# A change to a kernel

A Trainium2 kernel in raw Bass for eight cores. Each change is traced through the code before it is run; then its result is given, and at the end why.

## The inputs

From the reference program:

~~~python
D_MODEL = 1024
BATCH = 8
SEQ = 2048
DEPTH = 1
PLE_DIM = 256
D_FF = 2816
CONV_CH = 512
CONV_K = 3
SSM_WIDTH = 512
SSM_GROUP = 16
SSM_GROUPS = SSM_WIDTH // SSM_GROUP
SSM_STATE = 64
ALPHA = (2.0 * DEPTH) ** 0.25
BETA = (8.0 * DEPTH) ** -0.25
LN_EPS = 1e-5
IN_COLS = 3 * CONV_CH + SSM_WIDTH + 2 * D_MODEL
def setup_inputs(seed: int = 0) -> dict:
    key = jax.random.key(seed)
    ks = jax.random.split(key, 40)
    f32 = jnp.float32
    nrm = lambda k, shape, s: (jax.random.normal(k, shape, f32) * s)
    L = DEPTH
    def gain(k):
        return 1.0 + nrm(k, (L, D_MODEL), 0.01)
    def bias(k, n=D_MODEL):
        return nrm(k, (L, n), 0.01)
    n_idx = jnp.arange(SSM_STATE, dtype=f32)
    lam_re = -0.5 + nrm(ks[20], (L, SSM_GROUPS, SSM_STATE), 0.01)
    lam_im = math.pi * n_idx[None, None, :] + nrm(ks[21], (L, SSM_GROUPS, SSM_STATE), 0.01)
    log_step = jax.random.uniform(ks[22], (L, SSM_GROUPS), f32,
                                  math.log(0.001), math.log(0.1))
    return {
        "x": jax.random.normal(ks[0], (BATCH, SEQ, D_MODEL), f32),
        "p": jax.random.normal(ks[1], (DEPTH, BATCH, SEQ, PLE_DIM), f32),
        "ffn1_w_in": nrm(ks[2], (L, D_MODEL, 2 * D_FF), D_MODEL ** -0.5),
        "ffn1_w_out": nrm(ks[3], (L, D_FF, D_MODEL), BETA * D_FF ** -0.5),
        "ln1_g": gain(ks[4]),
        "ln1_b": bias(ks[5]),
        "mix_w_in": nrm(ks[6], (L, D_MODEL, IN_COLS), D_MODEL ** -0.5),
        "conv_w": nrm(ks[7], (L, CONV_K, CONV_CH), CONV_K ** -0.5),
        "conv_b": bias(ks[8], CONV_CH),
        "conv_w_out": nrm(ks[9], (L, CONV_CH, D_MODEL), BETA * CONV_CH ** -0.5),
        "ssm_lam_re": lam_re,
        "ssm_lam_im": lam_im,
        "ssm_log_step": log_step,
        "ssm_b_re": nrm(ks[23], (L, SSM_GROUPS, SSM_STATE, SSM_GROUP), (2.0 * SSM_GROUP) ** -0.5),
        "ssm_b_im": nrm(ks[24], (L, SSM_GROUPS, SSM_STATE, SSM_GROUP), (2.0 * SSM_GROUP) ** -0.5),
        "ssm_c_re": nrm(ks[25], (L, SSM_GROUPS, SSM_GROUP, SSM_STATE), (2.0 * SSM_STATE) ** -0.5),
        "ssm_c_im": nrm(ks[26], (L, SSM_GROUPS, SSM_GROUP, SSM_STATE), (2.0 * SSM_STATE) ** -0.5),
        "ssm_d": nrm(ks[27], (L, SSM_GROUPS, SSM_GROUP), 1.0),
        "ssm_w_glu": nrm(ks[28], (L, SSM_WIDTH, 2 * D_MODEL), BETA * SSM_WIDTH ** -0.5),
        "mix_w_out": nrm(ks[29], (L, D_MODEL, D_MODEL), BETA * D_MODEL ** -0.5),
        "ln2_g": gain(ks[10]),
        "ln2_b": bias(ks[11]),
        "ffn2_w_in": nrm(ks[12], (L, D_MODEL, 2 * D_FF), D_MODEL ** -0.5),
        "ffn2_w_out": nrm(ks[13], (L, D_FF, D_MODEL), BETA * D_FF ** -0.5),
        "ln3_g": gain(ks[14]),
        "ln3_b": bias(ks[15]),
        "ple_w_in": nrm(ks[16], (L, PLE_DIM, D_MODEL), BETA * PLE_DIM ** -0.5),
        "ple_w_gate": nrm(ks[17], (L, D_MODEL, D_MODEL), D_MODEL ** -0.5),
        "ln4_g": gain(ks[18]),
        "ln4_b": bias(ks[19]),
    }
~~~

## The kernel

This version passes the check below. Parts that the changes do not touch are left out, as marked.

~~~python
import math
from contextlib import ExitStack
import numpy as np
import concourse.bass as bass
import concourse.mybir as mybir
from concourse.bass_utils import run_bass_kernel_spmd
F32 = mybir.dt.float32
BF16 = mybir.dt.bfloat16
U8 = mybir.dt.uint8
AF = mybir.ActivationFunctionType
ALU = mybir.AluOpType
D = 1024
SEQ = 2048
DFF = 2816
NF = DFF // 128
NJ = NF // 2
PLE = 256
# ... lines 18 to 27 stand in the diff
KB = 1024
def chunk_of(k):
    return [i for i, (a, b) in enumerate(WCH) if a <= k < b][0]
def mixer_order():
    def cc(ct):
        return [("cc", ct, th) for th in range(2)]
    def cb(ct):
        return [("cb", ct, th) for th in range(2)]
    def gx(ft):
        return [("gx", ft, th) for th in range(2)]
    def gc(ft):
        return [("gc", ft, th) for th in range(2)]
    def su(a, b):
        return [("su", s) for s in range(a, b)]
    def half(th):
# ... lines 43 to 67 stand in the diff
            if s > 0:
# ... lines 69 to 81 stand in the diff
        embed_at = {3: (0,), 4: (1,), 5: (2, 3), 6: (4,), 7: (5, 6)}
        for s in range(8):
            out.append(("o", m, 1, s))
            if s > 0:
# ... lines 86 to 92 stand in the diff
def banks_of_uses():
    out, last, seen, b = {}, {}, [0] * 8, 0
    for k in psum_order():
        n = 1 if k[0] in ONE_BANK or k[0] == "gc" and k[2] < PRE else 2
        if b + n > 8:
            b = 0
        out[k] = (b, seen[b], [p for p in {last[i]: 0 for i in range(b, b + n) if i in last}])
        seen[b] += 1
        last.update((i, k) for i in range(b, b + n))
        b = (b + n) % 8
    return out
BANKS = banks_of_uses()
def weight_order():
    out = []
    for m in range(2):
# ... lines 108 to 112 left out
        out += [(("cc", m, 0), c), (("su", m), a), (("cb", m), b), (("cc", m, 1), c)]
        out += [(("gc", m, 0), a), (("gc", m, 1), c), (("gc", m, 2), b), (("gc", m, 3), a)]
        out += [(("gs", m, 1), b), (("gs", m, 0), a), (("gs", m, 2), c), (("gs", m, 3), b)]
        out += [(("f", m, 1, j), (a, b, c)[j % 3]) for j in range(NJ)]
        out += [(("pg", m, 0), c), (("pg", m, 1), b)]
# ... lines 118 to 122 left out
def last_use_of_weights(key):
# ... lines 124 to 127 left out
    if key[0] == "su":
        return ("su", key[1], 7)
    if key[0] == "cb":
        return ("cb", key[1], 3, 1)
    if key[0] == "gc":
        return ("gc", key[1], 2 * key[2] + 1, 1)
    if key[0] == "gs":
        return ("ga", key[1], 2 * key[2] + 1, 1)
    return ("pg", key[1], 7)
LN_SEQ = [{"o": (k[1], 2 * k[-2]), "mo": (k[1], 1), "pe": (k[1], 3)}[k[0]] + (k[-1],)
          for k in psum_order() if k[0] in ("o", "mo", "pe")]
LN_N = {k: i for i, k in enumerate(LN_SEQ)}
def tile_no(m, ln, s):
    return LN_N[m, ln, s]
def build_program():
# ... lines 143 to 145 left out
        return nc.dram_tensor(name, list(shape), F32, kind="ExternalInput").ap()
# ... lines 147 to 150 left out
    wo_d = [din("ffn%d_w_out" % i, (128, NF, D)) for i in (1, 2)]
    lng_d = [din("ln%d_g" % i, (1, D)) for i in range(1, 5)]
    lnb_d = [din("ln%d_b" % i, (1, D)) for i in range(1, 5)]
# ... lines 154 to 167 left out
    OFF = {}
# ... lines 169 to 185 left out
    def misc(shape, dtype=F32):
        nonlocal mo
        n = 1
        for s in shape:
            n *= s
        v = view(mo, dtype, shape)
        mo = (mo + n * (4 if dtype == F32 else 2) + 63) // 64 * 64
        return v
# ... lines 194 to 197 left out
    H = view(R1o, BF16, [NF, 1024])
    WOUT = view(R2o, BF16, [NF, 1024])
    WS = [view(OFF["R3"] + 8 * KB * i, BF16, [4096]) for i in range(3)] + [view(R2o + 36 * KB, BF16, [4096])]
    WS8 = [w.rearrange("p (k c) -> p k c", k=8) for w in WS]
    TOEP = view(OFF["S5C"], BF16, [32, 128])
    PT = view(OFF["S5C"] + 8 * KB, BF16, [32, 2, 64])
    QB = view(OFF["S5C"] + 16 * KB, BF16, [16, 2, 128])
    CSP = view(OFF["S5C"], F32, [2, 16, 129])
    IDF = misc([128])
    IDB = misc([128], BF16)
    XBo = mo
    MASK4 = misc([512])
    PWR = misc([2, 16, 8])
    mo = max(mo, XBo + 4 * KB)
    XB = [view(XBo + 2 * KB * i, BF16, [1024]) for i in range(2)]
    CW = misc([4, 4])
    VH = misc([2, 4, 2])
    SC = misc([16, 2])
    RHO = misc([16])
    P128 = misc([2, 16])
    CT = misc([2, 16, 2])
    DSK = misc([32])
    LNS = [misc([6]) for _ in range(2)]
    HALFPI = misc([1])
    ZZ1o = mo
    SM = misc([22, 16])
    PW = misc([2, 16, 9])
    mo = ZZ1o + 4160
    TO = mo
    TMPA = [misc([512]) for _ in range(2)]
    EPS4 = misc([1])
# ... lines 229 to 234 stand in the diff
    QN = view(OFF["X"] + 16 * KB, F32, [16, 2, 128])
    PNB = view(OFF["X"] + 16 * KB, BF16, [16, 2, 128])
    TMASK = view(OFF["X"] + 24 * KB, F32, [2, 4, 128])
    TA = view(R2o, F32, [16, 128])
    (LR, LI, LS, DT, AA, TH, MAG, ZR, ZI, T1, T2, T3, T4,
     AR, DEN, WR, WI, ER, NI, IR, II) = [SM[:, i, :] for i in range(21)]
    CS = view(R1o, F32, [2, 16, 128])
    SU4 = view(R1o + 16 * KB, BF16, [32, 8, 16])
    UT = view(R1o + 24 * KB, BF16, [32, 128])
    V = view(R1o + 32 * KB, F32, [16, 2, 128])
    TR = [view(R1o + 48 * KB + 4 * KB * i, F32, [4, 2, 128]) for i in range(2)]
    SBF = view(R1o + 56 * KB, BF16, [16, 2, 128])
# ... lines 247 to 256 left out
    HF = view(R1o, F32, [NF, 512])
    WPI, PTT = [H[:, 6:22, 128 * i:128 * i + 128].rearrange("p (k a) c -> p k a c", k=2) for i in range(2)]
    GB4 = [HF[:, 6:22, 64 * i:64 * i + 64] for i in (2, 3)]
    EEp = [view(ZZ1o, F32, [16, 64]), HF[:, 6:22, 256:320]]
# ... lines 261 to 263 left out
    PSALL = es.enter_context(nc.psum_tensor("psall", [128, 4096], F32))
    def bank(key, h=0):
        b = BANKS[key][0] + h
        return PSALL[:, 512 * b:512 * b + 512]
    def pair(key):
        b = BANKS[key][0]
        return PSALL[:, 512 * b:512 * b + 1024]
# ... lines 271 to 304 left out
    s_sbf = sem("sbf_done")
    s_silu = sem("silu_done")
    s_sig = sem("sigmoid_done")
    s_conv = sem("conv_done")
    s_z0 = sem("conv_first_term")
    def full(eng, key):
        eng.wait_ge(s_full, PSN[key] + 1)
    def free(ins, key):
        ins.then_inc(s_free[BANKS[key][0]], 1)
    def wait_freed(eng, key):
        eng.wait_ge(s_free[BANKS[key][0]], BANKS[key][1] + 1)
    x_v = x_d.rearrange("(m c s) d -> m c s d", m=2, s=8)
# ... lines 317 to 323 stand in the diff
        sp.wait_ge(s_pw, 1)
        sp.dma_start(out=cs_d, in_=CSP[:, :, :, 0:128]).then_inc(s_cs[0], 16)
        for m in range(2):
            for ln in range(3):
                if ln == 1:
                    if m == 0:
                        sp.wait_ge(s_cs[0], 16)
                    full(sp, ("o", m, 0, 7))
                    sp.dma_start(out=CS, in_=cs_d).then_inc(s_cs[1], 16)
                if ln == 1:
                    sp.wait_ge(s_tm, 16 * m + 4)
                elif ln == 2:
                    sp.wait_ge(s_y, tile_no(m, 1, 7) + 1)
                elif m == 1:
                    sp.wait_ge(s_y, tile_no(0, 2, 7) + 1)
                else:
                    sp.wait_ge(s_ptdv, 2)
                sp.dma_start(out=GB[:, 0, :], in_=lng_d[ln][0].partition_broadcast(128)).then_inc(s_gb, 16)
                sp.dma_start(out=GB[:, 1, :], in_=lnb_d[ln][0].partition_broadcast(128)).then_inc(s_gb, 16)
                if ln == 0:
                    if m == 0:
                        wait_freed(sp, ("tp", 3))
                    else:
                        full(sp, ("f", 1, 0, 8, 0))
                    for s in range(8):
                        if m == 1:
                            sp.wait_ge(s_out[s], 16)
                        sp.dma_start(out=X[:, s, :], in_=x_v[m, :, s, :]).then_inc(s_x[s], 16)
            for i, src in enumerate((lng_d[3], lnb_d[3])):
                full(sp, ("o", m, 1, 2 + i))
                sp.dma_start(out=GB4[i], in_=src[0].partition_broadcast(128).rearrange("p (a b) -> p a b", a=16)
                             ).then_inc(s_gb4, 16)
            for s in range(8):
                a = 0
                if m == 1 and s == 7:
                    a = 512
                    sp.wait_ge(s_last, 1)
                    sp.dma_start(out=o_v[m, :, s, 0:a], in_=X[:, s, 0:a]).then_inc(s_out[s], 16)
                sp.wait_ge(s_y, tile_no(m, 3, s) + 1)
                sp.dma_start(out=o_v[m, :, s, a:1024], in_=X[:, s, a:1024]).then_inc(s_out[s], 16)
        for s in range(8):
            sp.wait_ge(s_out[s], 32 if s < 7 else 48)
    def pool_program(pool):
        def load_f(m, st, j, halves=(0, 1)):
# ... lines 368 to 374 left out
        def load(key, src):
# ... lines 376 to 378 left out
            n = 3072 if key[0] == "gc" else 4096
            pool.dma_start(out=WS[i][:, 0:n], in_=src).then_inc(s_ws[i], 16)
# ... lines 381 to 383 left out
        def load_xt(m, th, a=0, b=512):
            pool.dma_start(out=XT[:, :, th * 512 + a:th * 512 + b],
                           in_=xt_d[m, th].rearrange("p (k c) -> p k c", k=8)[:, :, a:b]).then_inc(s_xt[th], 16)
        def rstd(m, ln, s):
            n = tile_no(m, ln, s)
# ... lines 389 to 392 left out
        for h, s_half in enumerate((s_xt[0], s_xt_k)):
# ... lines 394 to 405 left out
        for m in range(2):
            for st in range(2):
# ... lines 408 to 422 left out
                if st == 0:
                    load(("cc", m, 0), mcc_d[0])
                    load(("su", m), msu_d)
# ... lines 426 to 429 left out
                    for q in range(4):
                        load(("gc", m, q), mgc_d[q])
                    load(("gs", m, 1), mgs_d[1])
                    load(("gs", m, 0), mgs_d[0])
                    pool.wait_ge(s_sbf, 4 * m + 4)
# ... lines 435 to 441 left out
            for hf in range(2):
                load(("pg", m, hf), pwg_d[hf])
            if m == 0:
                load_f(1, 0, 0)
            for _, ln, s in [k for k in LN_SEQ if k[0] == m and k[1] >= 2]:
                if ln == 2 and s == 0:
                    full(pool, ("o", m, 1, 0))
                    pool.dma_start(out=WPI, in_=pwi_d.rearrange("p (k a c) -> p k a c", k=2, a=8)).then_inc(s_wpi, 16)
                if ln == 2 and s == 1:
                    full(pool, ("o", m, 1, 1))
                    pool.dma_start(out=PTT, in_=pt_d[m].rearrange("p (k a c) -> p k a c", k=2, a=8)).then_inc(s_p, 16)
                if m == 0 and ln == 2 and s == 7:
                    full(pool, ("o", 0, 1, 7))
                    load_f(1, 0, 1)
                if m == 0 and ln == 3 and s == 3:
                    full(pool, ("pg", 0, 3))
                    load_xt(1, 0)
                if m == 0 and ln == 3 and s == 6:
                    full(pool, ("pg", 0, 6))
                    load_xt(1, 1, 0, 384)
                if m == 0 and ln == 3 and s == 7:
                    full(pool, ("pg", 0, 7))
# ... lines 464 to 466 left out
                rstd(m, ln, s)
    def pe_program(pe):
# ... lines 469 to 477 left out
        def transposes(m, ln, s):
            key = ("t", m, ln, s)
            pe.wait_ge(s_xb, 24 * m + 8 * (ln - 1) + s + 1)
            take(key)
            psb = bank(key).bitcast(BF16)
# ... lines 483 to 485 left out
        def ffn_unit(m, st, f, th):
# ... lines 487 to 497 left out
            for h in range(2):
                for k in range(8):
                    if (m, st, f, th, h, k) == (0, 0, 0, 0, 0, 4):
                        pe.wait_ge(s_xt_k, 16)
                    ins = pe.matmul(bank(key, h), lhsT=w[:, k, 128 * h:128 * h + 128], rhs=XT[:, k, th * 512:(th + 1) * 512],
                                    start=k == 0, stop=k == 7)
            ins.then_inc(s_full, 1)
        def ffn_out(m, st, s):
            key = ("o", m, st, s)
            take(key)
            for h in range(2):
                for k in range(NF):
# ... lines 510 to 513 left out
                    ins = pe.matmul(bank(key, h), lhsT=H[:, k, s * 128:(s + 1) * 128],
                                    rhs=WOUT[:, k, h * 512:(h + 1) * 512], start=k == 0, stop=k == NF - 1)
            ins.then_inc(s_full, 1)
        def tables_pt(q):
# ... lines 518 to 522 left out
            for i in range(8):
                gp, ri = 4 * q + i // 2, i % 2
                ins = pe.transpose(pair(("pt", q))[:, i * 128:(i + 1) * 128], PN[:, gp, ri, :], IDF)
            ins.then_inc(s_full, 1)
        def tables_tp(q):
# ... lines 528 to 530 left out
            for par in range(2):
                sl = slice(par * 64, (par + 1) * 64)
                for gpl in range(4):
                    gp = 4 * q + gpl
                    for ri in range(2):
                        ins = pe.matmul(bank(("tp", q), par)[:, gpl * 128:(gpl + 1) * 128], lhsT=PNB[sl, gp, ri, :],
                                        rhs=QB[sl, gp, ri, :], start=ri == 0, stop=ri == 1)
            ins.then_inc(s_full, 1)
        def mixer_use(m, key):
            kind, full_key = key[0], (key[0], m) + key[1:]
            b0 = bank(full_key, 0)
            b1 = bank(full_key, 1) if kind not in ONE_BANK and not (kind == "gc" and key[1] < PRE) else b0
            if kind == "su":
                s = key[1]
                w = WS8[weights(("su", m))]
# ... lines 546 to 550 left out
            elif kind == "cc":
# ... lines 552 to 557 left out
                for h in range(2):
                    c0 = 256 * h + (ct % 2) * 128
                    for k in range(8):
                        ins = pe.matmul(bank(full_key, h), lhsT=w[:, k, c0:c0 + 128],
# ... lines 562 to 569 left out
            elif kind == "ut":
                q = key[1]
                if q == 0:
                    for s in range(4, 8):
                        wait_freed(pe, ("su", m, s))
# ... lines 575 to 579 left out
            elif kind == "e":
# ... lines 581 to 583 left out
                for gpl in range(4):
                    for par in range(2):
                        g = 2 * (4 * q + gpl) + par
                        for ri in range(2):
                            c0 = gpl * 256 + ri * 128
                            ins = pe.matmul(pair(full_key)[par * 64:(par + 1) * 64, c0:c0 + 128],
                                            lhsT=PT[:, g, ri, :], rhs=UT[:, g, :], start=True, stop=True)
            elif kind == "gx":
                ft, th = key[1:]
                w = WS[weights(("gc", m, ft // 2))][:, 1536 * (ft % 2):1536 * (ft % 2) + 1024]
# ... lines 594 to 598 left out
            elif kind == "gc":
                ft, th = key[1:]
                hs = slice(th * 512, (th + 1) * 512)
                w = WS[weights(("gc", m, ft // 2))][:, 1536 * (ft % 2):1536 * (ft % 2) + 1536]
                wgc = w[:, 0:1024].rearrange("p (k c) -> p k c", k=8)
                wco = w[:, 1024:1536].rearrange("p (k c) -> p k c", k=4)
                if ft == 0 and th == 0:
                    for i in range(4):
                        wait_freed(pe, ("cb", m, 2 + i // 2, i % 2))
                take(full_key)
                if ft >= PRE:
                    for k in range(8):
                        pe.matmul(b0, lhsT=wgc[:, k, :], rhs=XT[:, k, hs], start=k == 0, stop=k == 7)
                for k in range(4):
# ... lines 613 to 630 stand in the diff
                take(full_key)
                psb = b0.bitcast(BF16)
                for t in range(8):
                    ins = pe.transpose(psb[:, t * 128:(t + 1) * 128], STM[:, t, kt * 128:(kt + 1) * 128], IDB)
            elif kind == "gs":
                ft, th = key[1:]
                hs = slice(th * 512, (th + 1) * 512)
                w = WS[weights(("gs", m, ft // 2))][:, 2048 * (ft % 2):2048 * (ft % 2) + 2048]
                wgs = w[:, 0:1024].rearrange("p (k c) -> p k c", k=8)
                wgb = w[:, 1536:2048].rearrange("p (k c) -> p k c", k=4)
                take(full_key)
                for k in range(8):
                    pe.matmul(b0, lhsT=wgs[:, k, :], rhs=XT[:, k, hs], start=k == 0, stop=k == 7)
                if (ft, th) == MERGE[0]:
                    for kt in range(4):
                        wait_freed(pe, ("st", m, kt))
                for k in range(4):
                    ins = pe.matmul(b1, lhsT=wgb[:, k, :], rhs=ST_[:, k, hs], start=k == 0, stop=k == 3)
            else:
                ft, th = key[1:]
                hs = slice(th * 512, (th + 1) * 512)
# ... lines 652 to 657 left out
        def mix_out(m, s):
# ... lines 659 to 664 left out
            for h in range(2):
                for k in range(8):
                    ins = pe.matmul(bank(key, h), lhsT=MG[:, k, s * 128:(s + 1) * 128],
                                    rhs=WMO[:, k, h * 512:(h + 1) * 512], start=k == 0, stop=k == 7)
            ins.then_inc(s_full, 1)
        def gate(m, s):
            key = ("pg", m, s)
            sl = [weights(("pg", m, 0)), weights(("pg", m, 1))]
            wait_freed(pe, ("t", m, 3, s))
            take(key)
            for hf in range(2):
                for k in range(8):
                    ins = pe.matmul(bank(key, hf), lhsT=XT[:, k, s * 128:(s + 1) * 128],
                                    rhs=WS8[sl[hf]][:, k, :], start=k == 0, stop=k == 7)
            ins.then_inc(s_full, 1)
        def embed(m, s):
            key = ("pe", m, s)
            if s == 0:
                pe.wait_ge(s_p, 16 * (m + 1))
                pe.wait_ge(s_wpi, 16 * (m + 1))
            take(key)
            for hf in range(2):
                for kt in range(2):
                    ins = pe.matmul(bank(key, hf).rearrange("p (a c) -> p a c", a=4), lhsT=PTT[:, kt, s, :],
                                    rhs=WPI[:, kt, 4 * hf:4 * hf + 4, :], start=kt == 0, stop=kt == 1)
            ins.then_inc(s_full, 1)
        for key in psum_order():
# ... lines 692 to 704 left out
            elif kind == "pg":
                gate(*key[1:])
            elif kind == "pe":
                embed(*key[1:])
            else:
                mixer_use(key[1], (kind,) + key[2:])
    def act_program(act):
        def evac_t(m, ln, s):
            key = ("t", m, ln, s)
            full(act, key)
            free(act.activation(out=XT[:, :, s * 128:(s + 1) * 128],
                                in_=bank(key).bitcast(BF16).rearrange("p (a b) -> p a b", a=8), func=AF.Copy), key)
        def square(m, l, s, src_key):
            n = tile_no(m, l, s)
            if src_key is None:
                act.wait_ge(s_z4, 8 * m + s + 1)
            else:
                wait_freed(act, src_key)
            if s >= 2 and l in (0, 2):
                full(act, ("t", m, l + 1, s - 2))
            x, unused = X[:, s, :], JUNK if l == 1 else XB[s % 2]
            if l == 3:
                x, unused = x.rearrange("p (a b) -> p a b", a=16), EEp[s % 2]
            act.activation(out=unused, in_=x, func=AF.Square, accum_out=LNS[n % 2][:, 4:5]).then_inc(s_sq, 1)
        def cast(m, l, s):
            n = tile_no(m, l, s)
            act.wait_ge(s_y, n + 1)
            act.activation(out=XB[s % 2], in_=X[:, s, :], func=AF.Copy).then_inc(s_xb, 1)
        def tables_pt(q):
# ... lines 734 to 737 left out
            for i in range(4):
                gp = 4 * q + i
                ins = act.activation(out=PT[:, 2 * gp:2 * gp + 2, :, :],
                                     in_=pair(key)[:, i * 256:(i + 1) * 256].rearrange(
                                         "p (ri par n) -> p par ri n", ri=2, par=2), func=AF.Copy)
            free(ins, key)
        def tables_cast(i):
            if i < 2:
                act.wait_ge(s_ptdv, 2)
                act.activation(out=QB[:, 8 * i:8 * i + 8], in_=QN[:, 8 * i:8 * i + 8], func=AF.Copy).then_inc(s_ptan, 1)
            else:
                act.wait_ge(s_ptan, 4)
                for h in range(2):
# ... lines 751 to 757 stand in the diff
            if m == 0 and st == 0 and u == 2:
                act.wait_ge(s_v, 2)
                act.activation(out=MAG, in_=AA, func=AF.Exp)
                act.activation(out=RHO, in_=AA, func=AF.Exp, scale=8.0)
                act.activation(out=ER, in_=AA, func=AF.Exp, scale=-8.0)
                act.activation(out=ZI, in_=TH, func=AF.Sin, scale=1.0 / 32)
                act.activation(out=ZR, in_=TH, func=AF.Sin, scale=1.0 / 32, bias=HALFPI).then_inc(s_ptan, 1)
# ... lines 765 to 771 stand in the diff
        def mixer_use(m, key):
            kind, full_key = key[0], (key[0], m) + key[1:]
            b0 = bank(full_key, 0)
            b1 = bank(full_key, 1) if kind not in ONE_BANK and not (kind == "gc" and key[1] < PRE) else b0
            if kind == "su":
                full(act, full_key)
                free(act.activation(out=SU4[:, :, key[1], :], in_=b0.rearrange("p (g j) -> p g j", g=32),
                                    func=AF.Copy), full_key)
            elif kind == "cc":
                ct, th = key[1:]
                full(act, full_key)
# ... lines 783 to 801 left out
            elif kind == "ut":
                q = key[1]
                full(act, full_key)
                free(act.activation(out=UT[:, 8 * q:8 * q + 8, :].rearrange("p a b -> p (a b)"),
                                    in_=b0.bitcast(BF16), func=AF.Copy), full_key)
            elif kind == "gx":
# ... lines 808 to 813 left out
            elif kind == "gc" and key[1] >= PRE:
                ft, th = key[1:]
                full(act, full_key)
                wait_freed(act, ("cc", m, 3, th) if ft == PRE else ("gc", m, ft - 1, th))
                act.activation(out=TMPA[th], in_=b0, func=AF.Tanh, scale=0.5).then_inc(s_sig, 1)
            elif kind == "y":
                q = key[1]
                full(act, full_key)
                if q == 0:
                    act.wait_ge(s_sbf, 4 * m + 4)
                for par in range(2):
                    ins = act.activation(
                        out=STM[:, :, 128 * q:128 * q + 128].rearrange("p t (g two i) -> p two g t i", two=2, i=16)[:, par],
                        in_=bank(full_key, par).rearrange("p (g t i) -> p g t i", g=4, t=8),
# ... lines 828 to 834 left out
            elif kind == "gs":
# ... lines 836 to 839 left out
                free(act.activation(out=MT[u % 2], in_=pair(full_key).rearrange("p (a b) -> p a b", a=2),
                                    func=AF.Tanh, scale=0.5), full_key)
        def gate(m, s):
            key = ("pg", m, s)
            full(act, key)
            if s >= 2:
                act.wait_ge(s_z4, 8 * m + s - 1)
                act.wait_ge(s_sq, tile_no(m, 3, s - 2) + 1)
            free(act.activation(out=EEp[s % 2], in_=pair(key).rearrange("p (a b) -> p a b", a=16), func=AF.Sigmoid), key)
        act.wait_ge(s_const, 2)
        for key in psum_order():
# ... lines 851 to 854 left out
                tables_pt(key[1])
            elif kind == "o":
                m, st, s = key[1:]
                square(m, 2 * st, s, key)
                if s == 0:
                    cast(m, 2 * st, 0)
            elif kind == "t":
                m, ln, s = key[1:]
                evac_t(m, ln, s)
                if ln == 2:
                    if s < 4:
# ... lines 866 to 876 stand in the diff
                    square(m, 1, s, key)
# ... lines 878 to 885 stand in the diff
    def dve_program(dve):
        nv = 0
        def chain(ins):
            nonlocal nv
            ins.then_inc(s_v, 1)
            nv += 1
            dve.wait_ge(s_v, nv)
        def tt(o, a, b, op):
            chain(dve.tensor_tensor(o, a, b, op))
        def ts(o, a, s1, s2, op0, op1=None):
            if s2 is None:
                chain(dve.tensor_scalar(o, a, s1, None, op0))
            else:
# ... lines 899 to 905 stand in the diff
            if l == 3:
                x = x.rearrange("p (a b) -> p a b", a=16)
            gain, t = (GB[:, 0, :], T_LN[l][s % 2]) if l < 3 else (GB4[0], x)
            if l == 0:
                dve.wait_ge(s_x[s], 16 * (m + 1))
            if src_key is not None:
                full(dve, src_key)
            ins = dve.scalar_tensor_tensor(out=x, in0=x, scalar=scal, in1=src, op0=ALU.mult,
                                           op1=ALU.add, accum_out=st[:, 0:1])
            if src_key is None:
                ins.then_inc(s_z4, 1)
                dve.wait_ge(s_z4, 8 * m + s + 1)
            else:
                free(ins, src_key)
                wait_freed(dve, src_key)
            ts(st[:, 1:2], st[:, 0:1], -1.0 / 1024, None, ALU.mult)
            chain(dve.scalar_tensor_tensor(out=st[:, 2:3], in0=st[:, 1:2], scalar=st[:, 1:2], in1=eps, op0=ALU.mult,
                                           op1=ALU.subtract))
            def variance():
# ... lines 925 to 938 stand in the diff
            dve.wait_ge(s_rstd, n + 1)
            x = X[:, s, :]
            if l == 3:
                x = x.rearrange("p (a b) -> p a b", a=16)
            bias, t = (GB[:, 1, :], T_LN[l][s % 2]) if l < 3 else (GB4[1], x)
            if (m, l, s) == (1, 3, 7):
                dve.scalar_tensor_tensor(out=x[:, 0:8], in0=t[:, 0:8], scalar=LNS[n % 2][:, 5:6], in1=bias[:, 0:8],
                                         op0=ALU.mult, op1=ALU.add).then_inc(s_last, 1)
                x, t, bias = x[:, 8:16], t[:, 8:16], bias[:, 8:16]
            dve.scalar_tensor_tensor(out=x, in0=t, scalar=LNS[n % 2][:, 5:6], in1=bias,
                                     op0=ALU.mult, op1=ALU.add).then_inc(s_y, 1)
        def prologue():
# ... lines 951 to 953 left out
            yield
            dve.wait_ge(s_ptan, 2)
            def square(n):
                for _ in range(n):
                    tt(T1, ZR, ZR, ALU.mult)
                    tt(T2, ZI, ZI, ALU.mult)
                    tt(T3, ZR, ZI, ALU.mult)
                    tt(ZR, T1, T2, ALU.subtract)
                    ts(ZI, T3, 2.0, None, ALU.mult)
# ... lines 963 to 982 left out
            for _ in range(2):
                square(2)
                yield
            square(1)
# ... lines 987 to 989 left out
            yield
# ... lines 991 to 993 left out
            yield
            doubling(PW, 2, TA[:, :, 0:2])
            yield
            doubling(PW, 4, TA[:, :, 0:4])
            yield
            for k in range(8):
                cp(PWR[:, :, :, 7 - k], PW[:, :, :, k])
            yield
            square(2)
            yield
            square(1)
            unit_length()
            yield
# ... lines 1007 to 1011 left out
            yield
            for n in (2, 4, 8, 16):
                doubling(CSP, n, TA[:, :, 0:n])
                yield
            doubling(CSP, 32, TA[:, :, 0:32])
            yield
            doubling(CSP, 64, TA[:, :, 0:64])
            dve.tensor_copy(P128, CSP[:, :, :, 128]).then_inc(s_pw, 1)
            yield
# ... lines 1021 to 1028 left out
            yield
# ... lines 1030 to 1041 left out
            yield
            cmul(BBr, BBi, Bre, Bim, wide(WR), wide(WI), TAs, TAs)
            yield
            def v4(ap):
                return ap.rearrange("p g (s j) -> p g s j", s=8)
            def pw_b(pw, ri):
                return pw[:, ri, :, :].unsqueeze(3).broadcast_to([128, 16, 8, 16])
# ... lines 1049 to 1052 left out
            TA4 = v4(TA)
            PWQ = PW[:, :, :, 1:9]
            tt(PNr, pw_b(PWR, 0), bc_b(BBr), ALU.mult)
            yield
            tt(TA4, pw_b(PWR, 1), bc_b(BBi), ALU.mult)
            yield
            tt(PNr, PNr, TA4, ALU.subtract)
            yield
            tt(PNi, pw_b(PWR, 0), bc_b(BBi), ALU.mult)
            yield
            tt(TA4, pw_b(PWR, 1), bc_b(BBr), ALU.mult)
# ... lines 1064 to 1069 stand in the diff
            yield
            tt(TA4, pw_b(PWQ, 1), bc_b(BBi), ALU.mult)
            yield
            tt(QNr, QNr, TA4, ALU.subtract)
            yield
            tt(QNi, pw_b(PWQ, 1), bc_b(BBr), ALU.mult)
            yield
            tt(TA4, pw_b(PWQ, 0), bc_b(BBi), ALU.mult)
            yield
            dve.scalar_tensor_tensor(out=QNi, in0=QNi, scalar=-1.0, in1=TA4, op0=ALU.mult,
                                     op1=ALU.subtract).then_inc(s_ptdv, 1)
        def tables_tp(q):
            key = ("tp", q)
            full(dve, key)
            msk = MASK4.rearrange("p (a b) -> p a b", a=4).unsqueeze(1).broadcast_to([128, 2, 4, 128])
            tt(TMASK, pair(key).rearrange("p (a b c) -> p a b c", a=2, b=4), msk, ALU.mult)
            for gpl in range(4):
                for par in range(2):
                    g = 2 * (4 * q + gpl) + par
                    ins = dve.scalar_tensor_tensor(out=TOEP[:, g, :], in0=IDF, scalar=DSK[:, g:g + 1],
                                                   in1=TMASK[:, par, gpl, :], op0=ALU.mult, op1=ALU.add)
            free(ins, key)
# ... lines 1092 to 1098 stand in the diff
            free(dve.tensor_tensor(H[:, f, th * 512:(th + 1) * 512], TMPA[u % 2], bank(key, 1), ALU.mult), key)
            if m == 0 and st == 0:
                next(steps, None)
                if u == PT_AFTER[0]:
                    assert next(steps, "end") == "end"
        def rotate_in(m, q):
            key = ("e", m, q)
            g4 = slice(4 * q, 4 * q + 4)
            cr = CS[:, 0, g4, :].unsqueeze(2).broadcast_to([128, 4, 2, 128])
            ci = CS[:, 1, g4, :].unsqueeze(2).broadcast_to([128, 4, 2, 128])
            e = pair(key).rearrange("p (g r b) -> p g r b", g=4, r=2)
# ... lines 1110 to 1117 left out
            for gp in range(4 * q, 4 * q + 4):
                for ri in range(2):
                    ins = dve.tensor_tensor_scan(V[:, gp, ri, :], V[:, gp, ri, :], RHO[:, gp:gp + 1].broadcast_to([128, 128]),
                                                 SC[:, gp, ri:ri + 1], ALU.add, ALU.mult)
            chain(ins)
        def rotate_out(m, q):
            g4 = slice(4 * q, 4 * q + 4)
# ... lines 1125 to 1130 left out
            cp(SBF[:, g4, :, 0], SC[:, g4, :])
            tt(SBF[:, g4, 0, 1:128], t0[:, :, 0, :], t1[:, :, 1, :], ALU.subtract)
            dve.tensor_tensor(SBF[:, g4, 1, 1:128], t0[:, :, 1, :], t1[:, :, 0, :], ALU.add).then_inc(s_sbf, 1)
            dve.wait_ge(s_sbf, 4 * m + q + 1)
# ... lines 1135 to 1148 left out
        def mixer_use(m, key):
            kind, full_key = key[0], (key[0], m) + key[1:]
            b0 = bank(full_key, 0)
            b1 = bank(full_key, 1) if kind not in ONE_BANK and not (kind == "gc" and key[1] < PRE) else b0
# ... lines 1153 to 1169 left out
            elif kind == "gc":
# ... lines 1171 to 1173 left out
                if ft < PRE:
                    wait_freed(dve, ("gx", m, ft, th))
# ... lines 1176 to 1187 left out
                    full(dve, ("y", m, 3))
                free(dve.tensor_copy(ST_[:, key[1], :], b0.bitcast(BF16)), full_key)
            elif kind == "ga":
                ft, th = key[1:]
                t2, t3 = MT[MERGE_N[ft, th] % 2][:, 0, :], MT[MERGE_N[ft, th] % 2][:, 1, :]
                wait_freed(dve, ("gs", m, ft, th))
                full(dve, full_key)
                free(dve.scalar_tensor_tensor(out=t3, in0=t3, scalar=1.0, in1=b0, op0=ALU.add, op1=ALU.mult), full_key)
                wait_freed(dve, full_key)
                chain(dve.scalar_tensor_tensor(out=t2, in0=t2, scalar=1.0, in1=t3, op0=ALU.add, op1=ALU.mult))
                m1 = M1[ft][:, th * 512:(th + 1) * 512]
# ... lines 1199 to 1211 stand in the diff
        dve.memset(HALFPI, math.pi / 2)
        dve.memset(EPS4, 4 * EPS)
        dve.memset(EPS1, EPS)
# ... lines 1215 to 1220 stand in the diff
        for key in psum_order():
            kind = key[0]
            if kind == "f":
                ffn_unit(*key[1:])
            elif kind == "tp":
                tables_tp(key[1])
            elif kind == "o":
                m, st, s = key[1:]
                ln_sum(m, 2 * st, s, pair(key), key, 2 * ALPHA, EPS4)
                if behind is not None:
                    ln_out(*behind)
                behind = None
                ln_out(m, 2 * st, s)
# ... lines 1234 to 1244 stand in the diff
                    behind = None
            elif kind not in ("pt", "t", "pg"):
                mixer_use(key[1], (kind,) + key[2:])
    sp_program(nc.sync)
    pool_program(nc.gpsimd)
    pe_program(nc.tensor)
    act_program(nc.scalar)
    dve_program(nc.vector)
    es.close()
    return nc
_NC_CACHE = {}
def kernel(**inputs):
# ... lines 1257 to 1261 left out
    def rows(a):
# ... lines 1263 to 1269 left out
    for i in (1, 2):
        wi = rows(f["ffn%d_w_in" % i]).reshape(128, 8, 2, NJ, 2, 128)
        shared["ffn%d_w_in" % i] = flat(wi.transpose(3, 0, 4, 1, 2, 5), 2)
        shared["ffn%d_w_out" % i] = np.ascontiguousarray(rows(f["ffn%d_w_out" % i]))
    for i in range(1, 5):
        shared["ln%d_g" % i] = f["ln%d_g" % i].reshape(1, -1)
        shared["ln%d_b" % i] = f["ln%d_b" % i].reshape(1, -1)
    mwi, glu, cwo = rows(f["mix_w_in"]), rows(f["ssm_w_glu"]), rows(f["conv_w_out"])
# ... lines 1278 to 1285 left out
    shared["mix_w_out"] = np.ascontiguousarray(rows(f["mix_w_out"]))
    shared["ple_w_gate"] = flat(rows(f["ple_w_gate"]).reshape(128, 8, 2, 512).transpose(2, 0, 1, 3), 2)
    shared["ple_w_in"] = flat(rows(f["ple_w_in"]), 1)
# ... lines 1289 to 1296 left out
    for c in range(NCORES):
# ... lines 1298 to 1303 left out
        in_maps.append(d)
    res = run_bass_kernel_spmd(nc, in_maps, core_ids=list(range(NCORES)))
    return np.stack([np.asarray(r["out"], dtype=np.float32) for r in res.results], axis=0)
~~~

## The check

Each version is built for the chip and then run in the instruction-level simulator with its race detector on. The run must end, and the outputs must be finite and agree with the reference within bounds. A version can fail by a data race, a semaphore race, a deadlock, NaN or inf, wrong values, a read of memory that it has not written, or a refusal by the build. The simulator fills memory that was never written with NaN and refuses most reads of bytes that still belong to an earlier tile.

## Change 1, to the kernel above

~~~diff
--- before.py
+++ after.py
@@ -18,10 +18,11 @@
 ALPHA = 2.0 ** 0.25
 EPS = 1e-5
 NCORES = 8
-PT_AFTER = (31, 32, 33, 34)
+PT_AFTER = (32, 33, 34, 35)
 CAST_AFTER = (33, 34, 35)
-TP_AFTER = (36, 38, 40, 42)
+TP_AFTER = (37, 39, 41, 42)
 PRE = 4
+CAST_BEHIND = {0: 3, 1: 4, 2: 5, 4: 6, 5: 7}
 MERGE = [(ft, th) for ft in (2, 3, 0, 1, 4, 5, 6, 7) for th in range(2)]
 MERGE_N = {u: i for i, u in enumerate(MERGE)}
 WCH = [(0, 6), (6, 12), (12, 17), (17, 22)]
@@ -43,25 +44,27 @@
         return [("cc", 0, th), ("cc", 1, th)]
     out = half(0) + su(0, 4) + half(1) + su(4, 7) + cb(0) + su(7, 8) + [("ut", q) for q in range(4)]
     out += [("e", 0)] + cc(2) + cb(1) + gx(0) + [("e", 1)] + cc(3) + cb(2) + gx(1) + [("e", 2)] + cb(3) + [("e", 3)]
-    out += gx(2) + gx(3) + gc(0) + gc(1) + gc(4) + gc(5) + gc(6) + gc(7) + [("y", 0), ("y", 1)] + gc(2)
-    out += [("y", 2), ("y", 3)]
-    out += gc(3) + [("st", kt) for kt in range(4)]
+    out += gx(2) + gx(3) + gc(0) + gc(1) + gc(4) + gc(5) + gc(6) + gc(7) + [("y", q) for q in range(4)]
+    out += gc(2) + gc(3) + [("st", kt) for kt in range(4)]
     for ft, th in MERGE:
         out += [("gs", ft, th), ("ga", ft, th)]
     return out
 CCN = {k[1:]: i for i, k in enumerate([k for k in mixer_order() if k[0] == "cc"])}
-UNITS = [(f, th) for th in range(2) for f in range(4)] + [(f, th) for f in range(4, NF) for th in range(2)]
-UN = {u: i for i, u in enumerate(UNITS)}
+def units(m, st):
+    n = 4 if (m, st) == (0, 0) else 5
+    return [(f, th) for th in range(2) for f in range(n)] + [(f, th) for f in range(n, NF) for th in range(2)]
+UNITS = {(m, st): units(m, st) for m in range(2) for st in range(2)}
+UN = {(m, st) + u: i for m, st in UNITS for i, u in enumerate(UNITS[m, st])}
 def psum_order():
     out = []
     def unit(m, st, i):
-        out.append(("f", m, st) + UNITS[i])
+        out.append(("f", m, st) + UNITS[m, st][i])
         if m == 0 and st == 0 and i in PT_AFTER:
             out.append(("pt", PT_AFTER.index(i)))
         if m == 0 and st == 0 and i in TP_AFTER:
             out.append(("tp", TP_AFTER.index(i)))
     for m in range(2):
-        for i in range(len(UNITS)):
+        for i in range(2 * NF):
             unit(m, 0, i)
         for s in range(8):
             out.append(("o", m, 0, s))
@@ -69,13 +72,13 @@
                 out.append(("t", m, 1, s - 1))
         for k in mixer_order():
             out.append((k[0], m) + k[1:])
-            if k == ("su", 3):
+            if k == ("su", 1):
                 out.append(("t", m, 1, 7))
         for s in range(8):
             out.append(("mo", m, s))
             if 3 <= s < 7:
                 out.append(("t", m, 2, s - 3))
-        for i in range(len(UNITS)):
+        for i in range(2 * NF):
             unit(m, 1, i)
             if i < 4:
                 out.append(("t", m, 2, 4 + i))
@@ -86,7 +89,7 @@
                 out.append(("t", m, 3, s - 1))
             for e in embed_at.get(s, ()):
                 out += [("pg", m, e), ("pe", m, e)]
-        out += [("t", m, 3, 7), ("pg", m, 7), ("pe", m, 7)]
+        out[-1:] = [("t", m, 3, 7), ("pe", m, 6), ("pg", m, 7), ("pe", m, 7)]
     return out
 PSN = {k: i for i, k in enumerate(psum_order())}
 ONE_BANK = ("su", "cb", "ut", "st", "gx", "ga", "t")
@@ -229,6 +232,7 @@
     EPS1 = misc([1])
     EPS16 = misc([1])
     MHALF = misc([1])
+    ZEROS = misc([128], BF16)
     assert mo <= OFF["MISC"] + 16000
     GBs = view(OFF["GB"], F32, [6, 16, 16])
     PN = view(OFF["X"], F32, [16, 2, 128])
@@ -317,7 +321,7 @@
     o_v = out_d.rearrange("(m c s) d -> m c s d", m=2, s=8)
     def sp_program(sp):
         sp.dma_start(out=SM[:, 0:3, :].rearrange("p a b -> p (a b)"), in_=lam_d).then_inc(s_par, 16)
-        full(sp, ("f", 0, 0) + UNITS[3])
+        full(sp, ("f", 0, 0) + UNITS[0, 0][3])
         sp.dma_start(out=GBs[:, 0:4, :, :].rearrange("p a b c -> p (a b c)"), in_=bc_d).then_inc(s_bc, 16)
         sp.dma_start(out=DSK, in_=dsk_d).then_inc(s_bc, 16)
         sp.dma_start(out=CW.rearrange("p a b -> p (a b)"), in_=cw_d).then_inc(s_bc, 16)
@@ -613,18 +617,22 @@
                     ins = pe.matmul(b1, lhsT=wco[:, k, :], rhs=CBZ[:, k, hs], start=k == 0, stop=k == 3)
             elif kind == "y":
                 q = key[1]
-                pe.wait_ge(s_sbf, 4 * m + q + 1)
                 take(full_key)
                 for par in range(2):
-                    sl = slice(par * 64, (par + 1) * 64)
+                    pe.matmul(bank(full_key, par).rearrange("p (a b) -> p a b", a=4), lhsT=ZEROS, rhs=TOEP[:, 0:4, :],
+                              start=True, stop=False)
                     for gpl in range(4):
-                        gp = 4 * q + gpl
-                        g = 2 * gp + par
-                        o = bank(full_key, par)[:, gpl * 128:(gpl + 1) * 128]
-                        pe.matmul(o, lhsT=UT[:, g, :], rhs=TOEP[:, g, :], start=True, stop=False)
-                        for ri in range(2):
-                            ins = pe.matmul(o, lhsT=SBF[sl, gp, ri, :], rhs=QB[sl, gp, ri, :],
-                                            start=False, stop=ri == 1)
+                        g = 2 * (4 * q + gpl) + par
+                        pe.matmul(bank(full_key, par)[:, gpl * 128:(gpl + 1) * 128], lhsT=UT[:, g, :],
+                                  rhs=TOEP[:, g, :], start=False, stop=False)
+                pe.wait_ge(s_sbf, 4 * m + q + 1)
+                for gpl in range(4):
+                    gp = 4 * q + gpl
+                    for ri in range(2):
+                        for par in range(2):
+                            sl = slice(par * 64, (par + 1) * 64)
+                            ins = pe.matmul(bank(full_key, par)[:, gpl * 128:(gpl + 1) * 128], lhsT=SBF[sl, gp, ri, :],
+                                            rhs=QB[sl, gp, ri, :], start=False, stop=gpl == 3 and ri == 1)
             elif kind == "st":
                 kt = key[1]
                 wait_freed(pe, ("y", m, kt))
@@ -751,7 +759,7 @@
                     ins = act.activation(out=PNB[:, 8 * h:8 * h + 8], in_=PN[:, 8 * h:8 * h + 8], func=AF.Copy)
                 ins.then_inc(s_ptan, 1)
         def ffn_unit(m, st, f, th):
-            u = UN[f, th]
+            u = UN[m, st, f, th]
             if m == 0 and st == 0 and u == 1:
                 act.wait_ge(s_par, 16)
                 act.activation(out=DT, in_=LS, func=AF.Exp).then_inc(s_ptan, 1)
@@ -765,7 +773,7 @@
             key = ("f", m, st, f, th)
             full(act, key)
             if u >= 2:
-                wait_freed(act, ("f", m, st) + UNITS[u - 2])
+                wait_freed(act, ("f", m, st) + UNITS[m, st][u - 2])
             act.activation(out=TMPA[u % 2], in_=bank(key, 0), func=AF.Silu).then_inc(s_silu, 1)
             if m == 0 and st == 0 and u in CAST_AFTER:
                 tables_cast(CAST_AFTER.index(u))
@@ -866,11 +874,10 @@
                         square(m, 1, s + 3, ("mo", m, s + 3))
                     if s < 6:
                         cast(m, 1, s + 2)
-                elif s < 7:
+                elif s < (2 if ln == 3 else 7):
                     cast(m, ln - 1, s + 1)
-                elif ln == 3:
-                    square(m, 3, 5, None)
-                    square(m, 3, 6, None)
+                elif ln == 3 and s == 7:
+                    gate(m, 6)
             elif kind == "mo":
                 m, s = key[1:]
                 if s < 3 or s == 7:
@@ -878,8 +885,12 @@
                 if s in (1, 2):
                     cast(m, 1, s - 1)
             elif kind == "pg":
-                gate(*key[1:])
-            elif kind == "pe" and key[2] not in (5, 6):
+                m, s = key[1:]
+                if s != 6:
+                    gate(m, s)
+                if s in CAST_BEHIND:
+                    cast(m, 2, CAST_BEHIND[s])
+            elif kind == "pe":
                 square(key[1], 3, key[2], None)
             elif kind != "tp":
                 mixer_use(key[1], (kind,) + key[2:])
@@ -899,7 +910,7 @@
                 chain(dve.tensor_scalar(o, a, s1, s2, op0, op1))
         def cp(o, a):
             chain(dve.tensor_copy(o, a))
-        def ln_sum(m, l, s, src, src_key, scal, eps):
+        def ln_sum(m, l, s, src, src_key, scal, eps, before=None):
             n = tile_no(m, l, s)
             st = LNS[n % 2]
             x = X[:, s, :]
@@ -925,14 +936,16 @@
                 dve.wait_ge(s_sq, n + 1)
                 dve.scalar_tensor_tensor(out=st[:, 3:4], in0=st[:, 4:5], scalar=1.0 / 1024, in1=st[:, 2:3],
                                          op0=ALU.mult, op1=ALU.subtract).then_inc(s_var, 1)
-            if l == 3:
+            if before is not None:
+                ln_out(*before)
+            if l in (1, 3):
                 variance()
             if s == 0 and l < 3:
                 dve.wait_ge(s_gb, 32 * (3 * m + l + 1))
             elif s == 0:
                 dve.wait_ge(s_gb4, 32 * (m + 1))
             chain(dve.scalar_tensor_tensor(out=t, in0=x, scalar=st[:, 1:2], in1=gain, op0=ALU.add, op1=ALU.mult))
-            if l < 3:
+            if l in (0, 2):
                 variance()
         def ln_out(m, l, s):
             n = tile_no(m, l, s)
@@ -1064,6 +1077,7 @@
             yield
             dve.tensor_tensor(PNi, PNi, TA4, ALU.add).then_inc(s_ptdv, 1)
             dve.wait_ge(s_ptdv, 1)
+            yield
             cmul(BBr, BBi, Cre, Cim, wide(IR), wide(II), TAs, TAs)
             yield
             tt(QNr, pw_b(PWQ, 0), bc_b(BBr), ALU.mult)
@@ -1092,7 +1106,7 @@
             wait_freed(dve, key)
         steps = prologue()
         def ffn_unit(m, st, f, th):
-            u = UN[f, th]
+            u = UN[m, st, f, th]
             key = ("f", m, st, f, th)
             full(dve, key)
             dve.wait_ge(s_silu, (2 * m + st) * 44 + 8 * (m + st) + u + 1)
@@ -1199,13 +1213,13 @@
                 wait_freed(dve, ("gc", m, ft, th))
                 dve.scalar_tensor_tensor(out=MG[:, ft, th * 512:(th + 1) * 512], in0=m1, scalar=2.0, in1=t2,
                                          op0=ALU.mult, op1=ALU.add).then_inc(s_tm, 1)
-        def embed(m, s):
+        def embed(m, s, before):
             key = ("pe", m, s)
             full(dve, key)
             wait_freed(dve, ("pg", m, s))
             free(dve.tensor_tensor(EEp[s % 2], pair(key).rearrange("p (a b) -> p a b", a=16), EEp[s % 2], ALU.mult), key)
             wait_freed(dve, key)
-            ln_sum(m, 3, s, EEp[s % 2], None, ALPHA, EPS1)
+            ln_sum(m, 3, s, EEp[s % 2], None, ALPHA, EPS1, before)
         behind = None
         dve.memset(IDF, 1.0)
         dve.memset(MASK4, 1.0)
@@ -1215,6 +1229,7 @@
         dve.memset(EPS16, 16 * EPS)
         dve.memset(MHALF, -0.5)
         dve.memset(VH, 0.0)
+        dve.memset(ZEROS, 0.0)
         dve.memset(SC, 0.0).then_inc(s_const, 1)
         dve.wait_ge(s_idf, 2)
         dve.tensor_copy(IDB, IDF).then_inc(s_const, 1)
@@ -1234,11 +1249,9 @@
             elif kind in ("mo", "pe"):
                 m, s = key[1:]
                 if kind == "mo":
-                    ln_sum(m, 1, s, pair(key), key, 4 * ALPHA, EPS16)
+                    ln_sum(m, 1, s, pair(key), key, 4 * ALPHA, EPS16, behind)
                 else:
-                    embed(m, s)
-                if behind is not None:
-                    ln_out(*behind)
+                    embed(m, s, behind)
                 behind = (m, 1 if kind == "mo" else 3, s)
                 if s == 7:
                     ln_out(*behind)
~~~

### Trace

1. Hunks in diff order.
 - Constants: `PT_AFTER`, `TP_AFTER` move; `CAST_BEHIND` is new.
 - `mixer_order`: y0..y3 precede gc(2), gc(3).
 - `UNITS`/`UN` become per (m, st), with five leading features except at (0,0).
 - `psum_order`: t(1,7) moves behind su 1, and the tail becomes pg6, t7, pe6, pg7, pe7. `BANKS` is recomputed.
 - `ZEROS`: 256 bytes in MISC, cleared by DVE.
 - PE `y`: a zero matmul over each bank, TOEP terms, then the `s_sbf` wait, then SBF terms with par innermost.
 - ACT: `UN` lookups, casts of ln 3 moved behind gates, gate 6 moved behind evacuation of t7, squares at every pe.
 - DVE: `ln_sum` gains `before`; variance is earlier for l = 1; one more `yield` in the prologue.

2. Prologue count. DVE calls `next(steps, None)` once per unit of (0,0) and, at `u == PT_AFTER[0]`, demands the end. Formerly 32 calls (u = 0..31) exhausted the steps; one added yield needs at most 33, and u = 0..32 gives 33. The assert holds.

3. Do the casts still follow? `CAST_AFTER` stays (33, 34, 35). The increment `s_ptdv` to 2 comes at u = 32 at the latest. ACT issues silu 33 before `act.wait_ge(s_ptdv, 2)`, so DVE is not blocked by it. Casts 0 and 1 bring `s_ptan` to 4; cast 2 waits for 4 before PNB overwrites QN. tp0 comes after unit 37, tp3 after 42; XB, which shares bytes with MASK4, is first written by square of o0, behind `wait_freed(act, src_key)`, which DVE reaches after tp3.

4. Units with n = 5. The order is f0..f4 at th 0 (indices 0..4), f0..f4 at th 1 (5..9), then f5 th 0 at 10, up to f21 th 1 at 43: 44 units, as `s_silu`'s `* 44` needs. At st = 1 t(2,4..7) follow units 0..3, so th 1 begins at unit 5, after t(2,7). TMPA alternates on u with `UNITS[m, st][u - 2]`. Weight block j = 2 is now needed at unit 4, not 8. If pool loaded it only after a later unit, that would be a cycle; the pool loop's lines are left out. Three slots hold j = 0, 1, 2 together, so slot reuse itself forces no such wait.

5. t(1,7) after su 1. It needs cast(0,7), which ACT issues at t(1,6) (`s < 7` for ln 1), before the mixer. It writes XT columns 896:1024, which belong to th 1; half(1) comes after su(0,4). PE, ACT and DVE walk the same list. Closed.

6. MISC space. The printed allocations: IDF 512, IDB 256, XB region to 4864, small tensors to 5888, ZZ1 to 10048, TMPA to 14144, four constants to 14400, ZEROS to 14656. That is below 16000 counted from the printed allocations; lines before IDF are left out, and 1344 bytes remain for them.

7. Who writes ZEROS before PE reads it? `dve.memset(ZEROS, 0.0)` precedes the SC memset that raises `s_const`; DVE is strict FIFO, and PE reaches y after many waits on later DVE frees. The moving operand TOEP[:, 0:4] was written by tp0, with 0 times finite values. `[128,4,128]` matches the rearranged bank: 512 fp32 columns, one bank.

8. Accumulation in y. Four 128-column groups now stay open in each bank, and a start per group would clear its neighbours' bits. The Trainium skill's PSUM page says `first_mm` clears the bits of the whole 2 KiB bank over the quadrants written. Here only the zero matmul has `start=True`; its 128 output rows and 512 columns set every bit, and all later ones add. `stop` arrives only with gpl 3, and the page says `last_mm` has no observable effect. Sums are correct.

9. Row tiles. SBF terms use partitions 0:64 for par 0 and 64:128 for par 1, alternating, so they may overlap. The same page forbids different row tiles in one bank. par 0 writes `bank(full_key, 0)`, par 1 `bank(full_key, 1)`; "y" is not in `ONE_BANK`, so these are different banks.

10. Waits of y. UT is read before `s_sbf`, but the earlier e matmuls already read UT. SBF is still read behind `s_sbf` 4m+q+1. Does y2 or y3 before gc(2) block DVE's rotate_out? Where rotate_out is called is left out. If it hung on gc(2) this would be a cycle; ACT's y0, which already preceded gc(2), waits `s_sbf` 4m+4, which does not settle it. No printed line shows a cycle. Slots: gs2 reuses c after gc(3,1), still the last use of gc weight 1.

11. Tail order: o3 t2 pg0 pe0, o4 t3 pg1 pe1, o5 t4 pg2 pe2 pg3 pe3, o6 t5 pg4 pe4, o7 t6 pg5 pe5 pg6 t7 pe6 pg7 pe7. Casts: 0 at o0, 1 and 2 at t0 and t1, 3, 4, 5 at pg0, pg1, pg2, 6 at pg4, 7 at pg5. All eight, ascending, each before its transpose, so `s_xb` counts agree.

12. XB as junk: can a square overwrite a cast not yet transposed? Cast 4 goes into XB[0] at pg1; square of o6 also writes XB[0] but waits `full` of t(3,4), which PE issues after o5. Cast 7 at pg5 follows square o7 on ACT. Closed by `s - 2` in that wait.

13. Gate 6 on ACT now sits behind t7's evacuation. t7 needs cast 7, issued at pg5, which needs `s_y` of o7; DVE does that before pe5. Gate 6 needs pe4's `s_z4` and `s_sq`, already issued. DVE's pe6 waits for pg6 freed; ACT reaches it without needing pe6. Banks: pg6, t7, pe6, pg7 take 7, so nothing before pe7 needs pg6's banks. `load_xt(1, 1, 0, 384)` after pg6 ends at column 896 and leaves t7's columns alone.

14. `ln_sum` with `before`. For mo3: free, mean, ln_out(mo2), variance, t. ln_out(mo2) needs rstd of mo2, whose `s_var` was raised earlier. Variance waits for square mo3, which ACT issues after evacuating t(2,0); that needs cast(1,0). LNS alternates by n, so mo2 and mo3 use different slots. At l = 3, t is X in place, and variance, behind `s_sq`, still precedes it. Squares now run at pe in psum order, matching tile numbers, so `s_sq` and `s_y` stay ascending, also for pe2 then pe3.

15. Weighing: counts, banks and orders close on printed lines. The riskiest new access is the interleaved accumulation of y, closed by the zero matmul with the only `start=True` per bank. What remains is a deadlock through left-out lines, either DVE's rotate_out placement or pool's load of j = 2. The forecast is a pass.

Verdict before the run: it passes the check (chance of passing: 75 in 100).

### Result

The version passed the check. It also gave the right result on a Trainium2 chip.

## Why change 1 passed

A near version failed with a data race:

~~~text
PsumBankConflict: PSUM bank conflict (core 0): PE WRITE(psall) and the earlier PE WRITE(psall) both use PSUM bank 2, partitions 0-31, and nothing orders them: the earlier instruction is PE instruction #1745 and engine PE is only synchronized with PE instructions through #1708. PSUM collision: two Tensor Engine matmuls from different row tiles (stationary operands at SBUF partitions 0 and 64, tiling mode 64x128) write the same PSUM bank quadrant (partitions 0-127 and 0-127) without ordering. The PE array runs different row tiles of one tiling mode concurrently; on trn2 this is NRT error 1004 (PSUM_COLLISION) at 4 or more fp32 columns per matmul and silently wrong sums at 1-2 columns.
[cut]
~~~

From that version to this one (the hunks that bear on the fault; 2 others are left out):

~~~diff
--- before.py
+++ after.py
@@ -617,18 +618,20 @@
             elif kind == "y":
                 q = key[1]
+                take(full_key)
+                for par in range(2):
+                    pe.matmul(bank(full_key, par).rearrange("p (a b) -> p a b", a=4), lhsT=ZEROS, rhs=TOEP[:, 0:4, :],
+                              start=True, stop=False)
+                    for gpl in range(4):
+                        g = 2 * (4 * q + gpl) + par
+                        pe.matmul(bank(full_key, par)[:, gpl * 128:(gpl + 1) * 128], lhsT=UT[:, g, :],
+                                  rhs=TOEP[:, g, :], start=False, stop=False)
                 pe.wait_ge(s_sbf, 4 * m + q + 1)
-                take(full_key)
-                rows = [slice(0, 64), slice(64, 128)]
                 for gpl in range(4):
                     gp = 4 * q + gpl
-                    o = [bank(full_key, par)[:, gpl * 128:(gpl + 1) * 128] for par in range(2)]
-                    for i in range(2):
-                        for par in range(2):
-                            g, sl = 2 * gp + par, rows[i ^ par]
-                            pe.matmul(o[par], lhsT=UT[sl, g, :], rhs=TOEP[sl, g, :], start=i == 0, stop=False)
                     for ri in range(2):
                         for par in range(2):
-                            ins = pe.matmul(o[par], lhsT=SBF[rows[par], gp, ri, :], rhs=QB[rows[par], gp, ri, :],
-                                            start=False, stop=ri == 1)
+                            sl = slice(par * 64, (par + 1) * 64)
+                            ins = pe.matmul(bank(full_key, par)[:, gpl * 128:(gpl + 1) * 128], lhsT=SBF[sl, gp, ri, :],
+                                            rhs=QB[sl, gp, ri, :], start=False, stop=gpl == 3 and ri == 1)
             elif kind == "st":
                 kt = key[1]
~~~

The easiest place to break is the state-space output `y`, whose SBF matmuls now run with `par` innermost, so stationary operands at partitions 0 and 64 alternate and may run at once. `sl = slice(par * 64, (par + 1) * 64)` with `bank(full_key, par)` keeps it right: within a bank every 64-row matmul uses one row tile. The UT/TOEP terms use all 128 rows.

The near version broke that pairing. It cut UT and TOEP in half with `rows[i ^ par]` while still writing `o[par]`. For `par` 0 the bank received rows 0:64, then rows 64:128, then the SBF terms from rows 0:64 again. The message names operands "at SBUF partitions 0 and 64, tiling mode 64x128" in PSUM bank 2. It does not name the source pair: likely the `i` 0 and `i` 1 matmuls of one `par`, or the latter and the SBF matmul after it.

The deciding rule stands in the message and in the Trainium skill's PSUM page: different row tiles may not access one bank at the same time, and software must order them.

Four column groups also stay open per bank. The `ZEROS` matmul carries the only `start=True` there, so no later start clears a neighbour's bits.

The trace in hindsight. Step 9 decided it: the alternating row tiles go to separate banks, so each bank gets a single row tile. The near version also had a separate bank for each `par`, but sent both row tiles to each. Step 8 closed the other real risk, the open accumulation groups. Recounted and confirmed: 14656 bytes of MISC with 1344 left, 44 units with f5 at index 10, 33 prologue calls, 7 banks from pg6 to pg7, column 896. Steps 4 and 10 rested partly on left-out lines (the loading of j = 2 and the placing of `rotate_out`), and step 6 on those before `IDF`; the pass settles all three: no deadlock, no refused allocation.

To carry over. When matmuls of one tiling mode with stationary operands at different start partitions are interleaved for overlap, list for each PSUM bank quadrant which row tiles write it, and require a single row tile per bank quadrant or a wait or an explicit drain between them.
